# A change to a kernel

A Trainium2 kernel in Tile for eight cores. Each change is traced through the code before it is run; then its result is given, and at the end why.

## The inputs

From the reference program:

~~~python
D_MODEL = 1024
BATCH = 1
SEQ = 256
DEPTH = 4
N_MIXERS = 4
D_FF = 2816
EPS = 1e-6
MASK_VALUE = -1e30
DIL_PATTERNS = ((128, 1), (512, 4), (2048, 16))
N_GROUPS_A = len(DIL_PATTERNS)
HEADS_PER_GROUP = 8
HEAD_DIM_A = 64
ATTN_WIDTH = HEADS_PER_GROUP * HEAD_DIM_A
BAND_BLOCK = 64
CONV_WIDTH = 31
FOURIER_GROUPS = 4
FOURIER_GROUP_DIM = D_MODEL // FOURIER_GROUPS
GLA_HEADS = 4
GLA_DK = D_MODEL // 2
GLA_DV = D_MODEL
GLA_HEAD_K = GLA_DK // GLA_HEADS
GLA_HEAD_V = GLA_DV // GLA_HEADS
GLA_GATE_RANK = 16
GLA_TAU = 16.0
GLA_CHUNK = 64
N_ATTN_LAYERS = (DEPTH + 3) // 4
N_CONV_LAYERS = (DEPTH + 2) // 4
N_FOURIER_LAYERS = (DEPTH + 1) // 4
N_GLA_LAYERS = DEPTH // 4
kernel_name = "hybrid_interleaved_bidir_encoder"
F32 = jnp.float32
_drawn_inputs = setup_float32
def setup_float32(seed: int = 0) -> dict:
    key = jax.random.key(0)
    ks = iter(jax.random.split(key, 32))
    def nrm(shape, fan_in):
        return jax.random.normal(next(ks), shape, F32) * (fan_in ** -0.5)
    def gain(shape):
        return 1.0 + 0.02 * jax.random.normal(next(ks), shape, F32)
    def bias(shape, scale=0.02):
        return scale * jax.random.normal(next(ks), shape, F32)
    D = D_MODEL
    return {
        "x": jax.random.normal(next(ks), (BATCH, SEQ, D), F32),
        "norm_g": gain((DEPTH, 3, D)),
        "final_norm_g": gain((D,)),
        "ffn_w1": nrm((DEPTH, 2, D, D_FF), D),
        "ffn_w3": nrm((DEPTH, 2, D, D_FF), D),
        "ffn_w2": nrm((DEPTH, 2, D_FF, D), D_FF),
        "attn_w_qkv": nrm((N_ATTN_LAYERS, D, N_GROUPS_A * 3 * ATTN_WIDTH), D),
        "attn_w_o": nrm((N_ATTN_LAYERS, ATTN_WIDTH, D), ATTN_WIDTH),
        "conv_w_pw1": nrm((N_CONV_LAYERS, D, 2 * D), D),
        "conv_b_pw1": bias((N_CONV_LAYERS, 2 * D)),
        "conv_w_dw": nrm((N_CONV_LAYERS, CONV_WIDTH, D), CONV_WIDTH),
        "conv_b_dw": bias((N_CONV_LAYERS, D)),
        "conv_ln_g": gain((N_CONV_LAYERS, D)),
        "conv_ln_b": bias((N_CONV_LAYERS, D)),
        "conv_w_pw2": nrm((N_CONV_LAYERS, D, D), D),
        "conv_b_pw2": bias((N_CONV_LAYERS, D)),
        "fnet_w": nrm((N_FOURIER_LAYERS, D, D), D),
        "fnet_b": bias((N_FOURIER_LAYERS, D)),
        "gla_w_in": nrm((N_GLA_LAYERS, D, 2 * GLA_DK + 2 * GLA_DV), D),
        "gla_w_a1": nrm((N_GLA_LAYERS, 2, D, GLA_GATE_RANK), D),
        "gla_w_a2": nrm((N_GLA_LAYERS, 2, GLA_GATE_RANK, GLA_DK), GLA_GATE_RANK),
        "gla_b_a": bias((N_GLA_LAYERS, 2, GLA_DK), 0.1),
        "gla_norm_g": gain((N_GLA_LAYERS, GLA_DV)),
        "gla_w_o": nrm((N_GLA_LAYERS, GLA_DV, D), GLA_DV),
    }
def setup_float32(seed=0):
    import zlib
    import numpy as np
    out = dict(_drawn_inputs(seed))
    spreads = {}
    factors = {'final_norm_g': 2.773,
     'conv_b_pw1': 4.027,
     'conv_ln_g': 4.01,
     'conv_ln_b': 4.43,
     'conv_b_pw2': 2.822,
     'fnet_b': 3.279,
     'gla_b_a': 3.538,
     'gla_norm_g': 8.0}
    for name, (base, spread) in spreads.items():
        noise = np.random.default_rng([zlib.crc32(name.encode()), seed]).standard_normal(out[name].shape)
        drawn = base * np.exp(spread * noise) if base else spread * noise
        out[name] = __import__('jax').numpy.asarray(drawn.astype(out[name].dtype))
    for name, factor in factors.items():
        out[name] = (out[name] * factor).astype(out[name].dtype)
    return out
def setup_inputs():
    return {k: jnp.asarray(v).astype(jnp.bfloat16) for k, v in setup_float32(0).items()}
~~~

## The kernel

This version passes the check below. Parts that the changes do not touch are left out, as marked.

~~~python
import numpy as np
import ml_dtypes
from concourse import mybir
import concourse.bass as bass
BF = mybir.dt.bfloat16
F32 = mybir.dt.float32
U8 = mybir.dt.uint8
ACT = mybir.ActivationFunctionType
ALU = mybir.AluOpType
AX = mybir.AxisListType
GROUPS = [list(range(8))]
EPS = 1e-6
# ... lines 13 to 64 left out
def kernel(tc, ins, outs):
    nc = tc.nc
    V, S, T, P, SP = nc.vector, nc.scalar, nc.tensor, nc.gpsimd, nc.sync
# ... lines 68 to 79 left out
    ):
        PB = {"up": 3, "y": 2, "m": 3}
        def bk(tag, name=None, dt=F32, n=512):
            return ps.tile([128, n], dt, tag=tag, bufs=PB[tag], name=name or tag)
        pid = SP.partition_id()
        head = pid // 2
        half = pid % 2
        def gate(inst, after):
            if after is not None:
                tc.add_manual_dep(
                    inst.ins, after.ins.name,
                    mybir.DependencyInfo(mybir.DependencyClass.Sync, mybir.DependencyReason.DATA),
                    reason="paced load")
        def load(dst, src, after=None):
            i = SP.dma_start(out=dst, in_=src)
            gate(i, after)
            return i
        mms, clock = [], [0.0]
        def MM(o, w, x, start, stop):
            m = T.matmul(o, w, x, start=start, stop=stop, skip_group_check=True)
            clock[0] += x.shape[-1] / 2000.0
            mms.append((clock[0], m))
            return m
        def anchor(inst, us):
            clock[0] += us
            mms.append((clock[0], inst))
        def idle(us):
            clock[0] += us
        def cost(ap):
            n = 1
            for d in ap.shape:
                n *= d
            run = ap.shape[-1] * 2
            return n * 2 / 330e3 * (2 if run < 512 else 1) + 0.1
        def paced(pieces, lo=0.0, hi=0.95):
            cs = [cost(p[1]) for p in pieces]
            done, k = 0.0, 0
            for p, c in zip(pieces, cs):
                f = lo + (hi - lo) * done / sum(cs)
                done += c
                while mms[k][0] < f * clock[0] and k < len(mms) - 1:
                    k += 1
                load(p[0], p[1], mms[k][1])
            mms.clear()
            clock[0] = 0.0
        def warm(n):
# ... lines 126 to 131 stand in the diff
        ident = wp.tile([128, 128], BF, name="ident")
        ones = wp.tile([128, 128], BF, name="ones")
        V.memset(ones[:], 1.0 / 1024)
        xs = wp.tile([128, 2, 1024], BF, name="xs", tag="sh1")
        vec0 = wp.tile([8, 128], BF, name="vec0")
        vec1 = wp.tile([16, 128], BF, name="vec1")
        xo = wp.tile([128, 2, 128], BF, name="xo")
        S.dma_start(out=ident[:], in_=c_id[:, :])
        S.dma_start(out=vec0[:], in_=ins["norm_g"][0, 0].rearrange("(c p) -> c p", p=128))
        for t in range(2):
            load(xs[:, t, :], ins["x"][0, t * 128 : t * 128 + 128, :])
        ffw, ld, lg_, four = {}, {}, [], []
        def load_ffn(n):
            l, k = n // 2, n % 2
            w1 = fw.tile([128, 8, 352], BF, name="w1")
            w3 = fw.tile([128, 8, 352], BF, name="w3")
            w2 = fw.tile([128, 3, 1024], BF, name="w2")
            s1 = ins["ffn_w1"][l, k].rearrange("(c p) f -> p c f", p=128)
            s3 = ins["ffn_w3"][l, k].rearrange("(c p) f -> p c f", p=128)
            ffw[n] = (w1, w3, w2)
            out = []
            for c in range(0, 8, 2):
                out.append((w1[:, c : c + 2], s1[:, c : c + 2]))
                out.append((w3[:, c : c + 2], s3[:, c : c + 2]))
            for c in range(3):
                r = min(128, 352 - c * 128)
                out.append((w2[:r, c, :], ins["ffn_w2"][l, k, c * 128 : c * 128 + r]))
            ld[n] = out
            return out
        now(load_ffn(0))
        load(xo[:], ins["x"][0].rearrange("(t p) (r d) -> r p t d", p=128, d=128)[bass.ds(pid, 1)][0])
        slope = wp.tile([128, 6], F32, name="slope")
        load(slope[:], c_slope.rearrange("r p n -> r p n")[bass.ds(pid, 1)][0])
        load(vec1[0:12, :], ins["norm_g"].rearrange("l k (r p) -> r (l k) p", p=128)[bass.ds(pid, 1)][0])
        load(vec1[12:13, :], ins["final_norm_g"].rearrange("(r p) -> r p", p=128)[bass.ds(pid, 1)])
        vec2 = wp.tile([64, 128], BF, name="vec2")
        VO = {}
        def load_vecs():
            out = []
            r = 0
            def put(nm, n, src):
                nonlocal r
                VO[nm] = r
                out.append((vec2[r : r + n, :], src))
                r += n
            put("wdw", 31, ins["conv_w_dw"][0])
            bp = ins["conv_b_pw1"].rearrange("o (t r p) -> r (o t) p", t=2, p=128)
            put("bpw1", 2, bp[bass.ds(pid, 1)].rearrange("r t p -> (r t) p"))
            put("bdw", 1, ins["conv_b_dw"][:, :])
            put("lng", 1, ins["conv_ln_g"][:, :])
            put("lnb", 1, ins["conv_ln_b"][:, :])
            put("bpw2", 1, ins["conv_b_pw2"][:, :])
            put("fb", 1, ins["fnet_b"][:, :])
            put("ba", 2, ins["gla_b_a"][0])
            put("gn", 1, ins["gla_norm_g"][:, :])
# ... lines 187 to 191 left out
        def load_attn():
            out = []
            src = ins["attn_w_qkv"][0].rearrange("(c p) (t r d) -> r t p c d", p=128, r=8, d=64)
            order = [0, 3, 1, 4, 6, 7, 2, 5, 8]
            for n, t in enumerate(order):
# ... lines 197 to 199 left out
            out.append((wo[:], ins["attn_w_o"][0]))
# ... lines 201 to 203 left out
        def load_conv():
            out = []
            src = ins["conv_w_pw1"][0].rearrange("(c p) (t r d) -> r t p c d", p=128, r=8, d=128)
            for t in range(2):
                out.append((wpw1[:, :, t * 128 : t * 128 + 128], src[bass.ds(pid, 1), t][0]))
            src = ins["conv_w_pw2"][0].rearrange("(c p) d -> p c d", p=128)
# ... lines 210 to 214 left out
        def load_four():
            out = []
            src = ins["fnet_w"][0].rearrange("(c p) d -> p c d", p=128)
# ... lines 218 to 221 left out
            four.extend(out)
# ... lines 223 to 226 left out
        gwo = wp.tile([128, 1024], BF, name="gwo", tag="sh4")
        gmask = wp.tile([128, 2, 128], U8, name="gmask")
        def load_gla():
            out = []
            src = ins["gla_w_in"][0].rearrange("(c p) (r d) -> r p c d", p=128, d=128)
            idx = [head, head + 4, head * 2 + 8 + half, head * 2 + 9 - half, pid + 16]
            for n, t in enumerate(idx):
                out.append((gw[:, :, n * 128 : n * 128 + 128], src[bass.ds(t, 1)][0]))
            for d in range(2):
                out.append((ga1[:, :, d * 16 : d * 16 + 16], ins["gla_w_a1"][0, d].rearrange("(c p) r -> p c r", p=128)))
                out.append((ga2[d * 16 : d * 16 + 16, d * 128 : d * 128 + 128], ins["gla_w_a2"][0, d]))
            out.append((gwo[:], ins["gla_w_o"][0]))
            out.append((gmask[:], c_mask[:, :, :]))
            lg_.extend(out)
            return out
# ... lines 242 to 252 left out
        def initial():
            warm(34)
            pt = bk("m", "gps", BF, 1024)
            T.transpose(pt[:, 0:8], vec0[:], ident[0:8, 0:8])
            V.tensor_copy(gcol[:], pt[:, 0:8])
            for t in HALF:
                hT[t] = ac.tile([128, 8, 128], BF, tag=f"hT{t}", name=f"hT{t}")
                for c4 in range(2):
                    pt = bk(("up", "y")[t], "xps", BF, 1024)
                    for cc in range(4):
                        c = c4 * 4 + cc
                        T.transpose(pt[:, cc * 128 : cc * 128 + 128], xs[:, t, c * 128 : c * 128 + 128], ident[:])
                    for cc in range(4):
                        c = c4 * 4 + cc
                        if t == 0 and cc % 2:
                            S.activation(hT[t][:, c, :], pt[:, cc * 128 : cc * 128 + 128], ACT.Copy, scale=gcol[:, c : c + 1])
                        else:
                            V.tensor_scalar(hT[t][:, c, :], pt[:, cc * 128 : cc * 128 + 128], gcol[:, c : c + 1], None, op0=ALU.mult)
                xq = ac.tile([128, 1024], BF, name="xq", bufs=1)
                ssq[t] = ac.tile([128, 8], F32, tag=f"ssq{t}", name=f"ssq{t}")
                V.memset(ssq[t][:], 0.0)
                S.activation(xq[:], xs[:, t, :], ACT.Square, scale=1.0 / 32.0, accum_out=ssq[t][:, 0:1])
        def own_state():
            pt = bk("m", "ops", BF, 1024)
            T.transpose(pt[:, 0:13], vec1[0:13, :], ident[0:13, 0:13])
            V.tensor_copy(gown[:, 0, :], pt[:, 0:13])
            V.tensor_scalar(gown[:, 1, :], pt[:, 0:13], 0.5, None, op0=ALU.mult)
            pt = bk("m", "xops", BF, 1024)
            for t in HALF:
                T.transpose(pt[:, t * 128 : t * 128 + 128], xo[:, t, :], ident[:])
            for t in HALF:
                h[t] = ac.tile([128, 128], F32, name=f"h{t}")
                V.tensor_copy(h[t][:], pt[:, t * 128 : t * 128 + 128])
        def own_g(n, half=0):
            return gown[:, half, n : n + 1]
        def rcol(parts):
            rc = ac.tile([128, 1], F32, name="rc", bufs=4)
            V.reduce_sum(rc[:], parts, AX.X)
            V.tensor_scalar(rc[:], rc[:], EPS, None, op0=ALU.add)
            P.tensor_tensor(rc[:], rc[:], mhalf[:, 0:1], ALU.pow)
            return rc
        def brow(cols, name="rs", dt=F32):
            n = cols.shape[1]
            bp = bk("m", "bp")
            for i in range(n):
                MM(bp[:, i * 128 : i * 128 + 128], cols[:, i : i + 1].to_broadcast([128, 128]), identf[:], True, True)
# ... lines 299 to 305 stand in the diff
        def slot(part=2):
            if pending:
                for _ in range(part):
                    if next(pending[0], None) is None:
                        pending.clear()
                        break
        def scaled(base, gi):
            hp = ac.tile([128, 128], F32, name="hp", bufs=4)
            V.tensor_scalar(hp[:], base, own_g(gi), None, op0=ALU.mult)
            return hp
        def send_state(cc, t, src, scale, base, hp, gi, sems, dst, sqd):
            hg = ac.tile([128, 128], BF, name="hg", bufs=4)
            V.scalar_tensor_tensor(hg[:], src, own_g(gi, int(scale == 0.5)), hp[:], op0=ALU.mult, op1=ALU.add)
            hn = ac.tile([128, 128], F32, tag=f"h{t}", name=f"h{t}")
            V.scalar_tensor_tensor(hn[:], src, scale, base, op0=ALU.mult, op1=ALU.add)
            sq = ac.tile([128, 128], BF, name="sq", bufs=4)
            S.activation(sq[:], hn[:], ACT.Square)
            src = hg
            if gi == 12:
                fp = bk("m", "fp", BF, 1024)
                T.transpose(fp[:, 0:128], hg[:], ident[:])
# ... lines 327 to 332 stand in the diff
            so = ac.tile([128, 1], F32, name="so", bufs=4)
            V.tensor_copy(so[:], sp[:, 0:1])
            i2 = cc.remote_dma_broadcast_einops(sqd[:], so[:], remote_sem=sems[1], repeat="R p f -> S p (R f)")
            cc.wait_inc(sems[0], i1, acquire=[dst[:]])
            cc.wait_inc(sems[1], i2, acquire=[sqd[:]])
            h[t], hT[t], ssq[t] = hn, dst, sqd
        def out_tiles(t):
            dst = ac.tile([128, 8, 128], BF, tag=f"hT{t}", name=f"hT{t}")
            sqd = ac.tile([128, 8], F32, tag=f"ssq{t}", name=f"ssq{t}")
            return dst, sqd
        def evac(t, ys):
            y = ac.tile([128, 8, 128], BF, tag=f"ys{t}", name=f"ys{t}")
            V.tensor_copy(y[:, 0:4, :], ys[0][:].rearrange("p (c s) -> p c s", c=4))
            S.copy(y[:, 4:8, :], ys[1][:].rearrange("p (c s) -> p c s", c=4))
            return y
        def reduce_send(t, y, scale, gi):
            z = ac.tile([128, 8, 128], BF, tag=f"z{t}", name=f"z{t}")
            dst, sqd = out_tiles(t)
            with tc.collective(replica_groups=GROUPS, shared_outs=[z[:], dst[:], sqd[:]], sems=3, stream=f"s{t}") as cc:
                inc = cc.remote_dma_broadcast_einops(z[:], y[:], remote_sem=cc.sems[0], rearrange="R p S f -> S p R f")
                cc.wait_inc(cc.sems[0], inc, acquire=[z[:]])
                hp = scaled(h[t][:], gi)
                yield 1
                sm = bk("m", "sm")
                for r in range(8):
                    MM(sm[:, 0:128], ident[:], z[:, r, :], r == 0, r == 7)
                yield from send_state(cc, t, sm[:, 0:128], scale, h[t][:], hp, gi, cc.sems[1:3], dst, sqd)
        def start(gen):
            next(gen)
            pending.append(gen)
        def direct_send(t, src, base, hp, gi):
# ... lines 364 to 378 stand in the diff
            w1, w3, w2 = ffw.pop(nl)
            def up_half(t, fi, cs):
                f0, fn = FT[fi]
                for c in cs:
                    MM(ups[fi][:fn, 0:128], w1[:, c, f0 : f0 + fn], hT[t][:, c, :], c == 0, c == 7)
                    MM(ups[fi][:fn, 128:256], w3[:, c, f0 : f0 + fn], hT[t][:, c, :], False, c == 7)
            def scale_up(fi):
                f0, fn = FT[fi]
                tt = ac.tile([128, 2, 128], BF, name="tt", bufs=4)
                V.tensor_tensor(tt[:fn], ups[fi][:fn, 0:256].rearrange("p (a s) -> p a s", a=2),
                                rs[:fn].to_broadcast([fn, 2, 128]), ALU.mult)
                sg = ac.tile([128, 128], BF, name="sg", bufs=4)
                S.activation(sg[:fn], tt[:fn, 0, :], ACT.Silu)
                return tt, sg
            def gate_up(fi, tt, sg):
                fn = FT[fi][1]
                V.tensor_tensor(act[:fn, fi, :], sg[:fn], tt[:fn, 1, :], ALU.mult)
            def down(fi):
                f0, fn = FT[fi]
                for d in range(8):
                    MM(ys[d // 4][:, (d % 4) * 128 : (d % 4) * 128 + 128], w2[:fn, fi, d * 128 : d * 128 + 128], act[:fn, fi, :],
                       fi == 0 and d % 4 == 0, fi == 2)
            for t in HALF:
                act = ac.tile([128, 3, 128], BF, name="act")
                rc = rcol(ssq[t][:])
                ups = [bk("up") for _ in range(3)]
                up_half(t, 0, range(8))
                up_half(t, 1, range(8))
                rs = brow(rc[:])
                s0, s1 = scale_up(0), scale_up(1)
                if nl == 0 and t == 0:
                    own_state()
                up_half(t, 2, range(4))
                slot(1)
                gate_up(0, *s0)
                gate_up(1, *s1)
                up_half(t, 2, range(4, 8))
                s2 = scale_up(2)
                ys = [bk("y"), bk("y")]
                down(0)
                slot()
                gate_up(2, *s2)
                fill(8)
                down(1)
# ... lines 423 to 427 left out
                start(reduce_send(t, y, 0.5, gi))
        def attention(gi):
            with tc.sbuf_pool(name="mp_attn", bufs=2, reuse_waits="tile") as mp:
# ... lines 431 to 469 left out
                def vals(t, rc):
# ... lines 471 to 473 left out
                    S.activation(vs[:, t, :], vp[:, 0:192], ACT.Copy, scale=rc[:])
# ... lines 475 to 481 left out
                warm(36)
                mx, pr, sm, dg, pT, tp, op, oT, ys = ([None, None] for _ in range(9))
# ... lines 484 to 494 left out
                def norm_diag(t):
                    rl = mp.tile([128, 1], F32, name="rl")
                    V.tensor_tensor(rl[:], sm[t][:, 0:1], sm[t][:, 1:2], ALU.add)
# ... lines 498 to 522 left out
                out_proj(0, wo, oT[0][:], 1.0, gi)
                values(1)
                out_proj(1, wo, oT[1][:], 1.0, gi)
                warm(12)
# ... lines 527 to 530 left out
        def prep_vecs():
            pt = bk("m", "vps", BF, 1024)
            T.transpose(pt[:, 0:41], vec2[0:41, :], ident[0:41, 0:41])
            V.tensor_copy(vcol[:, 0:41], pt[:, 0:41])
            def one(k):
                if k % 2:
                    S.activation(diag[:, k, :], ident[:], ACT.Copy, scale=vcol[:, k : k + 1])
                else:
                    V.tensor_scalar(diag[:, k, :], ident[:], vcol[:, k : k + 1], None, op0=ALU.mult)
            for k in range(31):
                fillers.append(lambda k=k: one(k))
            o = VO["bpw1"] + 1
            V.tensor_scalar(hbg[:], vcol[:, o : o + 1], 0.5, None, op0=ALU.mult)
        def vc(nm, i=0):
            return vcol[:, VO[nm] + i : VO[nm] + i + 1]
        wab = wp.tile([128, 8, 256], BF, name="wab")
        def prep_four(units):
            for u in units:
                pt = bk("m", "abp")
                for cs in range(2):
                    for kc in range(2):
                        MM(pt[:, cs * 128 : cs * 128 + 128], dft[:, cs, kc, (u % 2) * 128 : (u % 2) * 128 + 128],
                           wf[:, u // 2 * 2 + kc, :], kc == 0, kc == 1)
                S.copy(wab[:, u, :], pt[:, 0:256])
        zpad = wp.tile([128, 286], BF, name="zpad")
        V.memset(zpad[:], 0.0)
        def conv(gi):
            with tc.sbuf_pool(name="mp_conv", bufs=2, reuse_waits="tile") as mp:
                cv, zc, zq, zb, hb, zst, zT, var, ms = ([None, None] for _ in range(9))
                def glu(t):
                    rc = rcol(ssq[t][:])
                    up = bk("up", "cup")
                    for c in range(8):
                        for i in range(2):
                            MM(up[:, i * 128 : i * 128 + 128], wpw1[:, c, i * 128 : i * 128 + 128], hT[t][:, c, :], c == 0 and i == 0, c == 7)
                    rs = brow(rc[:])
                    ct = mp.tile([128, 2, 128], F32, name="ct")
                    V.tensor_tensor(ct[:], up[:, 0:256].rearrange("p (a s) -> p a s", a=2), rs[:].to_broadcast([128, 2, 128]), ALU.mult)
                    th = mp.tile([128, 128], F32, name="th")
                    S.activation(th[:], ct[:, 1, :], ACT.Tanh, bias=hbg[:], scale=0.5)
                    V.tensor_scalar(th[:], th[:], 0.5, 0.5, op0=ALU.mult, op1=ALU.add)
                    V.scalar_tensor_tensor(zpad[:, 15 + t * 128 : 143 + t * 128], ct[:, 0, :], vc("bpw1"), th[:], op0=ALU.add, op1=ALU.mult)
                def taps(t, a, b, ks, first):
                    for k in ks:
                        MM(cv[t][:, a:b], diag[:, k, :], zpad[:, k + t * 128 + a : k + t * 128 + b], first and k == 0, k == 30)
                def biased(t):
                    zb[t] = mp.tile([128, 128], BF, name="zb")
# ... lines 578 to 585 stand in the diff
                        st = bk("m", "lst")
                        MM(st[:, 0:1], zb[t][:], ones[:, 0:1], True, True)
                        MM(st[:, 1:2], zq[t][:], ones[:, 0:1], True, True)
                        so = mp.tile([128, 2], F32, name="zso")
# ... lines 590 to 595 stand in the diff
                    var[t] = mp.tile([128, 1], F32, name="var")
                    V.scalar_tensor_tensor(var[t][:], ms[t][:, 0:1], ms[t][:, 0:1], ms[t][:, 1:2], op0=ALU.mult, op1=ALU.subtract)
                    V.tensor_scalar(var[t][:], var[t][:], -1.0, 0.0, op0=ALU.mult, op1=ALU.max)
                    V.tensor_scalar(var[t][:], var[t][:], EPS, None, op0=ALU.add)
                    P.tensor_tensor(var[t][:], var[t][:], mhalf[:, 0:1], ALU.pow)
                zn = [None, None]
                def center(t):
                    rows = bk("m", "lnr")
                    MM(rows[:, 0:128], ms[t][:, 0:1].to_broadcast([128, 128]), identf[:], True, True)
                    zn[t] = mp.tile([128, 128], F32, name="zn")
                    V.tensor_tensor(zn[t][:], zc[t][:], rows[:, 0:128], ALU.subtract)
                def norm(t):
                    rows = bk("m", "lnr")
                    MM(rows[:, 0:128], var[t][:].to_broadcast([128, 128]), identf[:], True, True)
                    V.tensor_tensor(zn[t][:], zn[t][:], rows[:, 0:128], ALU.mult)
                    za = mp.tile([128, 128], BF, name="za")
                    S.activation(za[:], zn[t][:], ACT.Silu, bias=vc("lnb"), scale=vc("lng"))
                    zT[t] = mp.tile([128, 8, 128], BF, name="zT")
                    hb[t] = mp.tile([128, 128], F32, name="hb2")
                    V.tensor_scalar(hb[t][:], h[t][:], vc("bpw2"), None, op0=ALU.add)
                    return za
                def gather(t, za):
# ... lines 618 to 623 stand in the diff
                        MM(pw[:, 0:128], wpw2[:, c, :], zT[t][:, c, :], c == 0, c == 7)
                    return direct_send(t, pw[:, 0:128], hb[t][:], hp[t], gi)
                hp = [None, None]
                glu(0)
                prep_four(range(0, 3))
                slot(1)
                warm(6)
                cv[0] = bk("y", "cv")
                taps(0, 0, 113, range(16), True)
                slot()
                taps(0, 0, 113, range(16, 31), True)
                glu(1)
                warm(10)
                idle(1.0)
                taps(0, 113, 128, range(31), False)
# ... lines 639 to 665 stand in the diff
                vs = mp.tile([128, 2, 256], BF, name="fvs", bufs=1)
                hb, hp, rc, fo = ([None, None] for _ in range(4))
                for t in HALF:
                    rc[t] = rcol(ssq[t][:])
                    vp = bk("up", "fv")
                    for c in range(8):
                        MM(vp[:, 0:256], hT[t][:, c, :], wab[:, c, :], c == 0, c == 7)
                    if t == 0:
                        slot(1)
                        warm(14)
                        slot()
                        warm(16)
                    V.tensor_scalar(vs[:, t, :], vp[:, 0:256], rc[t][:], None, op0=ALU.mult)
                    hb[t] = mp.tile([128, 128], F32, name="hb2")
                    V.tensor_scalar(hb[t][:], h[t][:], vc("fb"), None, op0=ALU.add)
                    hp[t] = scaled(hb[t][:], gi)
                warm(10)
                sends = []
                for t in HALF:
                    fo[t] = bk("y", "fo")
                    for k in range(4):
                        st, cs = k // 2, k % 2
                        MM(fo[t][:, 0:128], vs[:, st, cs * 128 : cs * 128 + 128], dft[:, 2 * cs, st, t * 128 : t * 128 + 128], k == 0, k == 3)
                g = direct_send(0, fo[0][:, 0:128], hb[0][:], hp[0], gi)
                next(g)
                warm(8)
                next(g, None)
                g = direct_send(1, fo[1][:, 0:128], hb[1][:], hp[1], gi)
                next(g)
                warm(8)
                pending.append(g)
        msk = wp.tile([128, 256], F32, name="msk")
        V.memset(msk[:], 1.0)
        V.memset(msk[:].rearrange("p (n c) -> p n c", c=64)[:, :, 0:1], 0.0)
        def gla(gi):
            with tc.sbuf_pool(name="mp_gla", bufs=2, reuse_waits="tile") as mp:
                K16 = 1.0 / 16.0
                ops, vs, sr, ew, pm, ks, sm4, rc_, r_, lr_, qk_, zp_, rp_, vp_, qp_ = ([None, None] for _ in range(15))
                def nc4(x):
                    return x.rearrange("p (n c) -> p n c", c=64)
                def project(t):
                    rc = rc_[t]
                    lr = bk("m", "lr")
                    for c in range(8):
                        MM(lr[:32, 0:128], ga1[:, c, :], hT[t][:, c, :], c == 0, c == 7)
# ... lines 711 to 738 left out
                def gate_act(t):
# ... lines 740 to 743 left out
                    S.activation(a[:], a[:], ACT.Exp, scale=-1.0)
# ... lines 745 to 750 left out
                    V.scalar_tensor_tensor(sr[t][:], rp_[t][:], vc("gn"), m[:], op0=ALU.mult, op1=ALU.mult)
                    yield
                def logs(t):
# ... lines 754 to 756 left out
                    for d in HALF:
                        S.activation(az[:, d, :], zp[:, d * 128 : d * 128 + 128], ACT.Abs, bias=vc("ba", d))
                    for d in HALF:
                        V.tensor_scalar(zm[:, d, :], zp[:, d * 128 : d * 128 + 128], vc("ba", d), 0.0, op0=ALU.add, op1=ALU.min)
                        S.activation(az[:, d, :], az[:, d, :], ACT.Exp, scale=-1.0)
# ... lines 762 to 768 left out
                def decay(t, lg):
# ... lines 770 to 775 left out
                    for d in HALF:
                        V.tensor_tensor_scan(cum[:, d, :], msk[:, 0:128], lg[:, d, :], 0.0, op0=ALU.mult, op1=ALU.add)
# ... lines 778 to 782 left out
                    for d in HALF:
                        S.activation(e[:, 1, d], df[:, d], ACT.Exp, scale=-K16)
                    for d in HALF:
                        S.activation(e[:, 0, d], df[:, d], ACT.Exp, scale=K16)
# ... lines 787 to 797 left out
                    S.activation(sm4[t][:], sl[:], ACT.Exp, scale=K16)
# ... lines 799 to 813 left out
                def update(d, step):
                    nck = (step, 3 - step)[d]
                    t, r0 = nck // 2, (nck % 2) * 64
                    up = bk(("up", "y")[d], "gup")
                    MM(up[:, 0:256], ks[t][r0 : r0 + 64, d, :], vs[t][r0 : r0 + 64, :], True, True)
                    li = (nck % 2) * 64 + (63, 0)[d]
                    us[d, step] = mp.tile([128, 256], F32, name=f"gust{d}{step}", bufs=1)
                    S.activation(us[d, step][:], up[:, 0:256], ACT.Copy, scale=ew[t][:, 0, d, li : li + 1])
                def state(d, step):
# ... lines 823 to 825 left out
                    if step:
                        V.scalar_tensor_tensor(st[:], prev[d], sm4[nck // 2][:, d, nck % 2, 1:2], st[:], op0=ALU.mult, op1=ALU.add)
                    prev[d] = st[:]
                    return lambda: V.tensor_scalar(sb[:, d, step, :], st[:], sm4[nxt // 2][:, d, nxt % 2, 0:1], None, op0=ALU.mult)
                def values_out(t):
                    vs[t] = mp.tile([128, 256], BF, name="gvs")
                    S.activation(vs[t][:], vp_[t][:, 0:256], ACT.Copy, scale=rc_[t][:])
# ... lines 833 to 838 left out
                slot(1)
                S.preload_act_table_set("natural_log_exp_and_others")
                vp_[0] = values(0)
                slot()
                gate(0)
                warm(6)
                rc_[1] = rcol(ssq[1][:])
                d0 = decay(0, diffs(*logs(0)))
                next(d0)
                project(1)
                next(d0)
                queries(1)
                l1 = logs(1)
                vp_[1] = values(1)
                next(d0)
                g0 = gate_act(0)
                values_out(0)
                values_out(1)
                gate(1)
                d1 = decay(1, diffs(*l1))
                next(d1)
                next(d1)
                next(d0)
                next(d1)
                keys(0)
                next(g0)
                warm(10)
                next(d0)
                next(d1)
                scores(0)
                update(0, 0)
                keys(1)
                next(d1)
                f00 = state(0, 0)
                f00()
                update(1, 0)
                update(1, 1)
                scores(1)
                update(1, 2)
                b0 = state(1, 0)
                b1 = state(1, 1)
                b1()
                update(0, 1)
                g1 = gate_act(1)
# ... lines 883 to 890 stand in the diff
                    for hf in range(2):
                        MM(op[t][:, hf * 128 : hf * 128 + 128], vs[t][:, hf * 128 : hf * 128 + 128], pm[t][:], True, False)
                        mm = []
                        for nck in (2 * t, 2 * t + 1):
                            if nck > 0:
                                mm.append((0, nck - 1, nck % 2))
                            if nck < 3:
                                mm.append((1, 2 - nck, nck % 2))
                        for i, (d, step, nl) in enumerate(mm):
                            MM(op[t][:, hf * 128 + nl * 64 : hf * 128 + nl * 64 + 64], sb[:, d, step, hf * 128 : hf * 128 + 128],
                               ops[t][:, 0, d, nl * 64 : nl * 64 + 64], False, i == len(mm) - 1 or mm[i + 1][2] != nl)
                def squares(t):
                    o2 = mp.tile([128, 2, 128], BF, name="go2")
                    S.activation(o2[:], op[t][:, 0:256].rearrange("p (a s) -> p a s", a=2), ACT.Square)
                    so = bk("m", "gso")
                    for hf in range(2):
                        MM(so[:, 0:1], o2[:, hf, :], ones256[:], hf == 0, hf == 1)
                    return so
                def rms(t, so):
                    ro[t] = mp.tile([128, 1], F32, name="gsob")
                    V.tensor_scalar(ro[t][:], so[:, 0:1], EPS, None, op0=ALU.add)
                    P.tensor_tensor(ro[t][:], ro[t][:], mhalf[:, 0:1], ALU.pow)
                def gated(t):
                    V.tensor_tensor(sr[t][:], op[t][:, 0:128], sr[t][:], ALU.mult)
                def finish(t):
                    rb = bk("m", "grb")
                    MM(rb[:, 0:128], ro[t][:].to_broadcast([128, 128]), identf[:], True, True)
# ... lines 918 to 943 stand in the diff
        attention(2)
        paced(load_ffn(1) + load_vecs() + load_ffn(2)[:4], 0.0, 0.8)
        prep_vecs()
# ... lines 947 to 964 stand in the diff
        fo = ac.tile([128, 2, 8, 128], BF, name="fo", bufs=1)
        for t in HALF:
            rc = rcol(ssq[t][:])
            V.tensor_scalar(fo[:, t, 0:4, :], hT[t][:, 0:4, :], rc[:], None, op0=ALU.mult)
            S.activation(fo[:, t, 4:8, :], hT[t][:, 4:8, :], ACT.Copy, scale=rc[:])
            SP.dma_start(out=out[0, t * 128 : t * 128 + 128, :], in_=fo[:, t].rearrange("p r d -> p (r d)"))
~~~

## The check

Each version is built for the chip and then run in the instruction-level simulator with its race detector on. The run must end, and the outputs must be finite and agree with the reference within bounds. A version can fail by a data race, a semaphore race, a deadlock, NaN or inf, wrong values, a read of memory that it has not written, or a refusal by the build. The simulator fills memory that was never written with NaN and refuses most reads of bytes that still belong to an earlier tile. Tile gives a tile its slot at its first write; tiles of one tag take their slots in the order in which the code first writes them, while other ready work may be reordered; a deadlock over slots is found when the kernel is built. The race detector takes semaphore waits and drains, with what follows from them, as order. Queue order serves between TensorE's matmuls and transposes, except in the row-tile case below; on another engine it does not order a compute instruction's write after an earlier compute instruction's read, whatever the distance. It also counts as data races, when nothing orders them, two engines on one PSUM bank and 32-partition quadrant, reads included; two matmuls from different row tiles of one tiling mode into one bank and quadrant; and two Pool instructions in which different Q7 cores both read or both write the same 16 partitions, the cores being counted from each operand's start partition. A wait on an engine's compute instruction covers its earlier compute instructions. Most reads of SBUF or PSUM bytes last written under another tensor's name are refused, padding included.

## Change 1, to the kernel above

~~~diff
--- before.py
+++ after.py
@@ -126,6 +126,16 @@
             w = bk("m", "warm")
             for _ in range(n):
                 T.matmul(w[:, 0:128], ones[:], ones[:], start=True, stop=True, skip_group_check=True)
+        feed = []
+        def drip(n, inst):
+            for _ in range(min(n, len(feed))):
+                p = feed.pop(0)
+                load(p[0], p[1], inst)
+        def follow(inst, first):
+            tc.add_manual_dep(
+                inst.ins, first.ins.name,
+                mybir.DependencyInfo(mybir.DependencyClass.NoSync, mybir.DependencyReason.DATA),
+                reason="send order")
         def now(pieces):
             for p in pieces:
                 load(p[0], p[1])
@@ -299,7 +309,7 @@
             rs = ac.tile([128, n, 128], dt, name=name)
             S.copy(rs[:], bp[:, 0 : n * 128].rearrange("p (n s) -> p n s", n=n))
             return rs
-        pending, fillers = [], []
+        pending, fillers, last_send = [], [], [None]
         def fill(n):
             for _ in range(min(n, len(fillers))):
                 fillers.pop(0)()
@@ -327,6 +337,7 @@
                 src = ac.tile([128, 128], BF, name="hgT")
                 V.tensor_copy(src[:], fp[:, 0:128])
             i1 = cc.remote_dma_broadcast_einops(dst[:], src[:], remote_sem=sems[0], repeat="R p f -> S p R f")
+            last_send[0] = cc.last_trigger
             yield 2
             sp = bk("m", "ss")
             MM(sp[:, 0:1], sq[:], ones[:, 0:1], True, True)
@@ -364,15 +375,15 @@
             dst, sqd = out_tiles(t)
             with tc.collective(replica_groups=GROUPS, shared_outs=[dst[:], sqd[:]], sems=2, stream=f"s{t}") as cc:
                 yield from send_state(cc, t, src, 1.0, base, hp, gi, cc.sems, dst, sqd)
-        def out_proj(t, w, x, scale, gi):
+        def out_proj(t, w, x, scale, gi, w0=14, w1=16):
             ys = [bk("y"), bk("y")]
             for d in range(8):
                 MM(ys[d // 4][:, (d % 4) * 128 : (d % 4) * 128 + 128], w[:, d * 128 : d * 128 + 128], x, True, True)
             y = evac(t, ys)
             if t == 1:
-                warm(14)
+                warm(w0)
                 slot(1)
-                warm(16)
+                warm(w1)
                 slot()
             start(reduce_send(t, y, scale, gi))
         def ffn(gi, nl):
@@ -578,8 +589,6 @@
                     S.activation(zb[t][:], cv[t][:, 0:128], ACT.Identity, bias=vc("bdw"))
                     zq[t] = mp.tile([128, 128], BF, name="zq")
                     S.activation(zq[t][:], cv[t][:, 0:128], ACT.Square, bias=vc("bdw"))
-                    zc[t] = mp.tile([128, 128], F32, name="zc")
-                    V.tensor_scalar(zc[t][:], cv[t][:, 0:128], vc("bdw"), None, op0=ALU.add)
                 def stats(t):
                     zst[t] = mp.tile([128, 8, 2], F32, name="zst")
                     with tc.collective(replica_groups=GROUPS, shared_outs=[zst[t][:]], sems=1, stream=f"s{t}") as cc:
@@ -590,6 +599,9 @@
                         V.tensor_copy(so[:], st[:, 0:2])
                         i1 = cc.remote_dma_broadcast_einops(zst[t][:], so[:], remote_sem=cc.sems[0], repeat="R p f -> S p R f")
                         cc.wait_inc(cc.sems[0], i1, acquire=[zst[t][:]])
+                    zc[t] = mp.tile([128, 128], F32, name="zc")
+                    V.tensor_scalar(zc[t][:], cv[t][:, 0:128], vc("bdw"), None, op0=ALU.add)
+                    return cc.last_trigger
                 def moments(t):
                     ms[t] = mp.tile([128, 2], F32, name="ms")
                     V.reduce_sum(ms[t][:], zst[t][:].rearrange("p r k -> p k r"), AX.X)
@@ -618,6 +630,7 @@
                     with tc.collective(replica_groups=GROUPS, shared_outs=[zT[t][:]], sems=1, stream=f"s{t}") as cc:
                         i1 = cc.remote_dma_broadcast_einops(zT[t][:], za[:], remote_sem=cc.sems[0], repeat="R p f -> S p R f")
                         cc.wait_inc(cc.sems[0], i1, acquire=[zT[t][:]])
+                    return cc.last_trigger
                 def project(t):
                     pw = bk("up", "pw")
                     for c in range(8):
@@ -639,27 +652,38 @@
                 biased(0)
                 cv[1] = bk("y", "cv")
                 taps(1, 0, 128, range(12), True)
-                stats(0)
+                paced(feed[:8], 0.05)
+                del feed[:8]
+                drip(2, stats(0))
                 taps(1, 0, 128, range(12, 31), False)
                 moments(0)
                 biased(1)
                 center(0)
-                stats(1)
-                warm(8)
-                gather(0, norm(0))
+                drip(1, stats(1))
+                prep_four(range(3, 4))
+                warm(4)
+                za = norm(0)
+                drip(2, gather(0, za))
                 hp[0] = scaled(hb[0][:], gi)
+                prep_four(range(4, 6))
+                warm(6)
                 moments(1)
                 center(1)
-                prep_four(range(3, 6))
+                warm(8)
+                prep_four(range(6, 8))
                 s0 = project(0)
                 next(s0)
+                t0 = last_send[0]
                 z1 = norm(1)
                 hp[1] = scaled(hb[1][:], gi)
                 next(s0, None)
-                gather(1, z1)
-                prep_four(range(6, 8))
+                t1 = gather(1, z1)
+                follow(t1, t0)
+                drip(2, t1)
+                warm(14)
                 s1 = project(1)
                 next(s1)
+                drip(2, last_send[0])
                 pending.append(s1)
         def fourier(gi):
             with tc.sbuf_pool(name="mp_four", bufs=2, reuse_waits="tile") as mp:
@@ -883,8 +907,6 @@
                 next(g1)
                 b2 = state(1, 2)
                 b2()
-                next(g0)
-                update(0, 2)
                 op, ro, og = [None, None], [None, None], [None, None]
                 def outputs(t):
                     op[t] = bk("up", "gop")
@@ -918,26 +940,30 @@
                     og[t] = mp.tile([128, 128], BF, name="gog")
                     V.tensor_tensor(og[t][:], sr[t][:], rb[:, 0:128], ALU.mult)
                 outputs(0)
+                q0 = squares(0)
                 next(g0)
+                next(g0)
+                update(0, 2)
                 f01 = state(0, 1)
+                gated(0)
                 f01()
-                q0 = squares(0)
                 b0()
                 rms(0, q0)
                 f02 = state(0, 2)
                 f02()
-                outputs(1)
-                gated(0)
+                warm(8)
                 next(g1)
                 next(g1)
+                finish(0)
+                outputs(1)
+                out_proj(0, gwo, og[0][:], 1.0, gi)
                 q1 = squares(1)
                 rms(1, q1)
-                finish(0)
                 gated(1)
+                warm(8)
+                finish(1)
+                out_proj(1, gwo, og[1][:], 1.0, gi, 4, 12)
                 S.preload_act_table_set("silu_and_others")
-                out_proj(0, gwo, og[0][:], 1.0, gi)
-                finish(1)
-                out_proj(1, gwo, og[1][:], 1.0, gi)
         initial()
         ffn(1, 0)
         paced(load_attn(), 0.0, 0.85)
@@ -947,18 +973,21 @@
         ffn(3, 1)
         paced(ld[2][4:] + load_conv() + load_four()[:2])
         ffn(4, 2)
-        paced(four[2:] + load_ffn(3) + load_ffn(4)[:2])
+        paced(four[2:] + load_ffn(3)[:2])
+        feed.extend(ld[3][2:] + load_ffn(4)[:4])
         conv(5)
-        paced(ld[4][2:] + load_ffn(5)[:5], 0.1)
+        mms.clear()
+        clock[0] = 0.0
         ffn(6, 3)
-        paced(ld[5][5:] + load_ffn(6)[:6])
+        paced(feed + ld[4][2:] + load_ffn(5)[:4], 0.1)
         ffn(7, 4)
-        paced(ld[6][6:] + load_gla()[:5], 0.1)
+        paced(ld[5][4:] + load_ffn(6)[:8])
         fourier(8)
-        paced(lg_[5:] + load_ffn(7)[:3], 0.1)
+        paced(ld[6][8:] + load_gla()[:6], 0.1)
         ffn(9, 5)
-        paced(ld[7][3:], 0.1)
+        paced(lg_[6:] + load_ffn(7)[:4], 0.1)
         ffn(10, 6)
+        paced(ld[7][4:], 0.1)
         gla(11)
         ffn(12, 7)
         slot()
~~~

### Trace

1. The diff, hunk by hunk.
 - New helpers `feed`, `drip` (SP loads gated on a given instruction) and `follow` (NoSync edge). New cell `last_send`, set to `cc.last_trigger` in `send_state`.
 - `out_proj` gains `w0=14, w1=16`; these are only warm counts, in tag "m".
 - In conv, the `zc` write moves from `biased` into `stats`, after the collective. `stats` and `gather` return `cc.last_trigger`. `prep_four` units are respread, and a `paced` call and five `drip` calls are added.
 - In gla, `next(g0)`, `update(0, 2)`, `squares(0)`, `gated(0)`, `finish(0)`, `outputs(1)` and the two `out_proj` calls are reordered. Tags "up" (3), "y" (2) and "m" (3) are touched. The silu preload moves to the end.
 - In the driver, the split points of the load lists change for n = 3 to 7 and for gla.

2. Is every piece of `ld[3]` loaded before `ffn(6, 3)`? `load_ffn` makes 8 pieces of w1/w3 and 3 of w2, so 11. `load_ffn(3)[:2]` is paced before conv. `feed` takes `ld[3][2:]` (9) and `load_ffn(4)[:4]` (4), so 13. `paced(feed[:8], 0.05)` loads ld3[2..9] and `del feed[:8]` leaves 5: ld3[10] and ld4[0..3]. `drip(2, stats(0))` takes ld3[10] and ld4[0]. `drip(1, stats(1))` takes ld4[1]. `drip(2, gather(0, za))` takes ld4[2] and ld4[3]. The last two drips find `min(2, 0)` = 0 and do nothing. All of n = 3 is written before `ffn(6, 3)`.

3. What happens to `ld[4]`? After `ffn(6, 3)`, `paced(feed + ld[4][2:] + load_ffn(5)[:4], 0.1)` has an empty `feed` and loads ld4[2..10]. Pieces 2 and 3 (w1 and w3, chunks 2 and 3) are therefore loaded twice, by two DMAs to the same bytes. The Trainium skill says DMAs on one queue are not ordered and that a completion semaphore is needed. Both writes go through the same tile under the same name, so Tile tracks the write-after-write and emits the wait. The bytes are identical, and the readers in `ffn(7, 4)` come later in the code. It is wasted bandwidth, not a fault.

4. The remaining splits. `load_ffn(5)[:4]` meets `ld[5][4:]`; `load_ffn(6)[:8]` meets `ld[6][8:]`; `load_gla()[:6]` meets `lg_[6:]`; `load_ffn(7)[:4]` meets `ld[7][4:]`. Each completing call precedes its consumer: `ffn(9, 5)`, `ffn(10, 6)`, `gla(11)`, `ffn(12, 7)`. No piece is missing.

5. Can weight slots deadlock? The pool's `bufs` is left out. At the feed point n = 2 has been consumed and n = 3, 4 are live. After `ffn(6, 3)`: 4, 5. After `ffn(7, 4)`: 5, 6. After `ffn(9, 5)`: 6, 7. At most two generations are live. The old order wrote n = 5 before `ffn(6, 3)` read n = 3, so three were live. The need for slots falls.

6. Does `paced` inside conv find anchors? It indexes `mms[k]`, so the list must not be empty. The previous `paced` cleared it, but `glu(0)`, `prep_four`, `taps` and `glu(1)` have since appended many entries. It clears `mms` and the clock again. After conv the driver clears both; `ffn(6, 3)` refills them before the next call, and `ffn(10, 6)` fills them before the new `paced(ld[7][4:], 0.1)`. All gates point to instructions already emitted, so no load depends on a later one through them.

7. Is `zc` ready and are its operands legal? `stats(t)` now ends with `V.tensor_scalar(zc[t][:], cv[t][:, 0:128], vc("bdw"), None, op0=ALU.add)`: one PSUM input on VectorE and an fp32 SBUF output. `center(t)` is the first reader and follows: `center(0)` after `stats(0)`, `center(1)` after `stats(1)`. Before that read only `cv[0]` and `cv[1]` hold the two "y" slots, and the printed conv lines allocate no third "y" tile afterwards. ScalarE also reads that bank in `biased`; the pair is in one tile, and Tile serializes same-bank accesses of two engines. Closed.

8. Do the collective changes order anything backwards? `next(s0)` runs `send_state` to `yield 2`, past `last_send[0] = cc.last_trigger`, so `t0` is the first state broadcast of half 0. `next(s0, None)` finishes it. `t1 = gather(1, z1)` is emitted afterwards, and `follow(t1, t0)` makes t1 later, with the same argument direction as `gate`. t0 needs `project(0)`, hence `gather(0)` on all cores; none of these needs t1. The order is the same on every core, so there is no cycle. Semaphore counts and streams are untouched. Whether `cc.last_trigger` takes a Sync edge is not shown in the printed code.

9. Does a drip load block a trigger? It waits on a trigger already emitted. That trigger needs `so` or `za`, which come from work on earlier data, not on the dripped weights for n = 3 and 4. No loop.

10. `prep_four` units: 0-2, then 3, then 4-5, then 6-7. All eight are written into `wab` before fourier reads it. Each "m" tile is drained by its own `S.copy`.

11. Does gla still compute everything before use? `outputs(0)` needs, for nck 0, sb[1,2]; for nck 1, sb[0,0] and sb[1,1]. `b2()`, `f00()` and `b1()` precede it. `outputs(1)` needs, for nck 2, sb[0,1] and sb[1,0]; for nck 3, sb[0,2]. `f01()`, `b0()` and `f02()` precede it in the new order. `state(0, 2)` needs `us[0, 2]`; `update(0, 2)` now comes after `outputs(0)` but before `f02`. `prev[0]` runs through steps 0, 1, 2 in order.

12. Generator counts: g0 gets one `next` after `keys(0)` and two after `squares(0)`, three as before. g1 still gets three. `gated(0)` reads `sr[0]` after g0's third, and `gated(1)` reads `sr[1]` after g1's third. `finish(0)` follows `gated(0)` and `rms(0)`; `finish(1)` follows `rms(1)` and `gated(1)`. No stale `sr`.

13. PSUM slots in gla. The "up" order was gup(0,2), gop0, gop1 and is now gop0, gup(0,2), gop1. gop0 is held until `gated(0)`; gup is freed by the `S.activation` in `update`. Could a tile read only by the late g0 stages starve a slot? The homes of `rp_` and others are left out. Old code wrote two "up" tiles before g0's third stage; new code writes one, and gup comes after that stage. Between the second and third stages, the need is not greater. gop0 now precedes the second stage, as gup(0,2) preceded only the third; an "up" tile freed only by the second stage would leave gop0 one other slot short, yet `update(0, 1)` used this tag before both stages in either order and its tile frees itself. gop1 follows all releases.

14. "m" and "y". `gso` from `squares(0)` is read by `rms(0)`, with no printed "m" allocation between. `out_proj(0)` takes both "y" slots and `evac` drains them before `out_proj(1)`. In `out_proj(1)`, `slot(1)` reaches `yield 2`, and `slot()` exhausts the generator and clears `pending` before `start` appends half 1. The silu preload is after the copies; the Exp activations precede it.

15. Weighing. No missing bytes, circular wait or unordered access was found. The only oddity is the double load of ld4[2..3], closed by Tile's tracking of one tile. The riskiest access is `outputs(1)` reading sb[0,2], closed by `f02()` before it. Residual risk lies in the edges on collective triggers and the unseen "up" tenants. The forecast is a pass.

Verdict before the run: it passes the check (chance of passing: 79 in 100).

### Result

The version passed the check.

## Why change 1 passed

A near version read memory that it had not written, or went out of bounds:

~~~text
concourse.bass_interp.WorkerFailure: Worker process crashed during simulation: 1 (exit code 1), 3 (exit code 1), 4 (exit code 1), 6 (exit code 1), 7 (exit code 1), 8 (exit code 1)
Worker 1 raised RuntimeError: Attempt to read data for sbuf tensor dft_148 (id: 24) accessed memory that's uninitialized
(The other workers' errors are in this exception's `raised`, and on stderr.)
~~~

From that version to this one:

~~~diff
--- before.py
+++ after.py
@@ -974,7 +974,6 @@
         paced(ld[2][4:] + load_conv() + load_four()[:2])
         ffn(4, 2)
-        mms.clear()
-        clock[0] = 0.0
-        feed.extend(four[2:] + load_ffn(3) + load_ffn(4)[:2])
+        paced(four[2:] + load_ffn(3)[:2])
+        feed.extend(ld[3][2:] + load_ffn(4)[:4])
         conv(5)
         mms.clear()
~~~

The place that could most easily have broken is the Fourier data that conv consumes early. Straight after `glu(0)`, conv calls `prep_four(range(0, 3))`, whose matmuls read `dft[:, cs, kc, ...]` and `wf[:, u // 2 * 2 + kc, :]`. The first load from `feed` inside conv is `paced(feed[:8], 0.05)`, which stands later, after both halves' `glu`. Whatever `prep_four(range(0, 3))` needs must therefore be issued before `conv(5)`.

`paced(four[2:] + load_ffn(3)[:2])` does that. Only weights for `ffn(6, 3)` and `ffn(7, 4)` go into `feed`, and both read theirs after conv.

The near version moved `four[2:]` into `feed` with `feed.extend(four[2:] + load_ffn(3) + load_ffn(4)[:2])`. `prep_four` then came before the DMA that fills `dft`, and the simulator reported "sbuf tensor dft_148 ... uninitialized". Likely the reader is the first `abp` matmul; the message names no instruction. `load_four`'s middle lines are left out, so the position of `dft` in `four` rests on that message.

The deciding rule is the stated check: a matmul's read of memory not yet written is refused. In the code, the producing load must precede its reader; a load issued later cannot supply it.

The trace in hindsight. The forecast was right, but the risk shown by the near version was not closed. Step 2 followed `ld[3]` out of `feed` correctly, and step 4 went through the remaining splits without `four[2:]`. Step 10 established that `wab` is written before fourier reads it, but did not ask who writes `dft` and `wf` before `prep_four(range(0, 3))`.

The counts recompute: 13 pieces in `feed`, 8 then 2, 1 and 2 taken, ld4[2..3] loaded twice.

Step 5 rested on an unprinted `bufs`, step 8 on the unseen `cc.last_trigger`, and step 13 on unseen "up" tenants. The pass settles these doubts for the build and the simulator; a chip was not run.

To carry over. When a change defers loads into a queue that is drained inside a later phase, list for each deferred tile its first reader in that phase and check that the drain stands before it, including early preparation for the following phase.
